# A change to a kernel

A Trainium2 kernel in Tile for eight cores. Each change is traced through the code before it is run; then its result is given, and at the end why.

## The inputs

From the reference program:

~~~python
D_MODEL = 1024
BATCH = 1
SEQ = 256
DEPTH = 1
MEM_LEN = 256
EPS = 1e-5
GLA_HEADS = 4
GLA_WIDTH_V = D_MODEL // 2
GLA_DV = GLA_WIDTH_V // GLA_HEADS
GLA_DK = GLA_DV // 2
GLA_WIDTH_K = GLA_HEADS * GLA_DK
GLA_GATE_RANK = 16
GLA_TAU = 16.0
GLA_CHUNK = 64
SGU_WIDTH = D_MODEL // 2
SGU_GROUPS = 4
SGU_GROUP_DIM = SGU_WIDTH // SGU_GROUPS
SGU_CHUNK = 128
N_BRANCH = 2
OFF_Q = 0
OFF_K = OFF_Q + GLA_WIDTH_K
OFF_V = OFF_K + GLA_WIDTH_K
OFF_R = OFF_V + GLA_WIDTH_V
OFF_A = OFF_R + GLA_WIDTH_V
OFF_U = OFF_A + GLA_GATE_RANK
OFF_SV = OFF_U + SGU_WIDTH
OFF_G = OFF_SV + SGU_WIDTH
IN_COLS = OFF_G + N_BRANCH * D_MODEL
XATTN_HEADS = 4
XATTN_DH = D_MODEL // XATTN_HEADS
N_EXPERTS = 32
TOP_K = 4
D_FF_EXPERT = D_MODEL
SWIGLU_ALPHA = 1.702
SWIGLU_LIMIT = 7.0
MOE_BLOCK = 128
kernel_name = 'hybrid_gla_sgu_xattn_moe_layer'
~~~

The reference program's inputs, by name, type and shape, before any split over the cores:

~~~text
x: bfloat16 [1, 256, 1024]
mem: bfloat16 [1, 256, 1024]
norm_mix_g: bfloat16 [1, 1024]
w_in: bfloat16 [1, 1024, 4624]
gla_w_a2: bfloat16 [1, 16, 256]
gla_b_a: bfloat16 [1, 256]
gla_out_g: bfloat16 [1, 512]
sgu_norm_g: bfloat16 [1, 512]
sgu_norm_b: bfloat16 [1, 512]
sgu_w: bfloat16 [1, 4, 128, 128]
sgu_b: bfloat16 [1, 4, 128]
w_proj_a: bfloat16 [1, 512, 1024]
w_proj_b: bfloat16 [1, 512, 1024]
w_mix_out: bfloat16 [1, 1024, 1024]
norm_x_g: bfloat16 [1, 1024]
norm_mem_g: bfloat16 [1, 1024]
w_xq: bfloat16 [1, 1024, 1024]
w_xk: bfloat16 [1, 1024, 1024]
w_xv: bfloat16 [1, 1024, 1024]
w_xo: bfloat16 [1, 1024, 1024]
norm_ffn_g: bfloat16 [1, 1024]
w_router: bfloat16 [1, 1024, 32]
b_router: bfloat16 [1, 32]
w_e1: bfloat16 [1, 32, 1024, 2048]
b_e1: bfloat16 [1, 32, 2048]
w_e2: bfloat16 [1, 32, 1024, 1024]
b_e2: bfloat16 [1, 32, 1024]
norm_final_g: bfloat16 [1024]
~~~

## The kernel

This version passes the check below. Parts that the changes do not touch are left out, as marked.

~~~python
from concourse import mybir
import concourse.bass as bass
BF = mybir.dt.bfloat16
F32 = mybir.dt.float32
H = mybir.dt.float16
U8 = mybir.dt.uint8
I32 = mybir.dt.int32
AF = mybir.ActivationFunctionType
OP = mybir.AluOpType
AX = mybir.AxisListType
RG = [list(range(8))]
EPS = 1e-5
CAP = 64
LIM = 64
MORE = 192
NCHUNK = 15
DEPTH = 2.4
WARM = 11
def input_shard_spec():
    a8 = ("core_a", "core_b", "hbm")
    a4 = ("core_a", "core_b")
    return {
# ... lines 23 to 40 left out
def kernel(tc, ins, outs, dump=None):
    nc = tc.nc
    V, S, P, T, G = nc.vector, nc.scalar, nc.sync, nc.tensor, nc.gpsimd
    if dump is None:
        dump = lambda *a: None
    DEP = mybir.DependencyInfo(mybir.DependencyClass.Sync, mybir.DependencyReason.DATA)
    ORDER = mybir.DependencyInfo(mybir.DependencyClass.NoSync, mybir.DependencyReason.DATA)
    def after(later, earlier):
        tc.add_manual_dep(later.ins, earlier.ins.name, ORDER, reason="engine order")
        return later
    with tc.sbuf_pool(name="sb", bufs=1) as sb, \
            tc.tile_pool(name="wk", bufs=NCHUNK) as wkp, \
            tc.tile_pool(name="t4", bufs=3) as t4p, \
            tc.tile_pool(name="t1", bufs=5) as t1p, \
            tc.tile_pool(name="pw", bufs=1, space=bass.MemoryType.PSUM) as pwp, \
            tc.tile_pool(name="ps", bufs=7, space=bass.MemoryType.PSUM) as psp:
        def st(shape, dt, name):
            return sb.tile(shape, dt, name=name)
        def tb(shape, dt, name):
            return t4p.tile(shape, dt, name=name, tag="t4")
        def tm(shape, dt, name):
            return t1p.tile(shape, dt, name=name, tag="t1")
        def wc(shape, dt, name):
            return wkp.tile(shape, dt, name=name, tag="wc")
        cnt = [0]
        def ps(dt=F32):
            cnt[0] += 1
            return psp.tile([128, 512 if dt == F32 else 1024], dt, name=f"ps{cnt[0]}", tag="ps")
# ... lines 69 to 94 left out
        def act_set(name, after):
            tc.add_manual_dep(S.preload_act_table_set(name).ins, after.ins.name, DEP, reason="keep the table in place")
        def pl_(out, in_, us, depth=DEPTH):
            i = P.dma_start(out=out, in_=in_)
            ahead = 0.0
            for prev, d in reversed(paced):
                ahead += d
                if ahead >= depth:
                    tc.add_manual_dep(i.ins, prev.ins.name, DEP, reason="pace the loads")
                    break
            paced.append((i, us))
            return i
        def wcols(off, n):
            return win[:, bass.ds(off, n)].rearrange("(k p) f -> p k f", p=128)
        def kp(ap):
            return ap.rearrange("(k p) f -> p k f", p=128)
        xin = ins["x"][0]
        cxw = wc([128, 2, 2048], BF, "cx")
# ... lines 113 to 133 left out
        def gl_(out, in_):
            small.append(G.dma_start(out=out, in_=in_))
# ... lines 136 to 185 left out
        we2 = ins["w_e2"][0]
        chunks = {}
        W2Q = {}
        def load_chunk(key, w):
            t = wc([128, 8, 512], BF, f"w{key[0]}_{key[1]}_{key[2]}")
            src = w[key[1], :, key[2] * 512:(key[2] + 1) * 512].rearrange("(k p) f -> p k f", p=128)
            for i in range(4):
                pl_(t[:, i * 2:i * 2 + 2, :], src[:, i * 2:i * 2 + 2, :], 0.79)
            chunks[key] = t
        ucum = st([128, 128], BF, "ucum")
        cmask = st([128, 2, 128], U8, "cmask")
        def late_constants():
            V.tensor_scalar(ucum[:], utri[:], 1.0 / 16, None, op0=OP.mult)
            V.memset(ucum[0:64, 64:128], 0.0)
            for t in range(2):
                V.tensor_scalar(cmask[:, t, :], ucum[:], 0.0, None, op0=OP.is_gt)
        def rstd_small(ss, n, parts, cols, name):
            a = st([parts, cols], F32, name + "_a")
            V.tensor_scalar(a[:], ss, 1.0 / n, EPS, op0=OP.mult, op1=OP.add)
            r = st([parts, cols], F32, name + "_r")
            G.tensor_tensor(r[:], a[:], mhalf[0:parts, 0:cols], op=OP.pow)
            return r
        def warm(src, n):
            w = pwp.tile([128, 512], F32, name=f"warm{cnt[0]}", tag="warm")
            cnt[0] += 1
            for _ in range(n):
                T.matmul(w[:, 0:src.shape[-1]], lhsT=identh[:], rhs=src, start=True, stop=True)
        def warm_bf(src, n):
            w = pwp.tile([128, 512], F32, name=f"warm{cnt[0]}", tag="warm")
            cnt[0] += 1
            for _ in range(n):
                T.matmul(w[:], lhsT=onesf[:], rhs=src, start=True, stop=True)
        pool_rstd = []
        def norm_tile(src, t, square, scale, name, behind=None):
            ss = st([128, 1], F32, f"{name}_ss{t}")
            junk = tb([128, 1024], BF, f"{name}_junk{t}")
            if square is S:
                sq_ = S.activation(junk[:], src[:, t, :], AF.Square, accum_out=ss[:])
            else:
                sq_ = square.scalar_tensor_tensor(junk[:], src[:, t, :], 1.0, src[:, t, :], op0=OP.mult, op1=OP.mult, accum_out=ss[:])
            if behind is not None:
# ... lines 227 to 231 left out
            scale.tensor_scalar(hn[:], src[:, t, :], r[:], None, op0=OP.mult)
            return hn
        def transpose_tile(hn, t, g, hT, strided, behind=None):
            p_ = ps(H)
            pv = p_[:].rearrange("p (k c) -> p k c", k=8)
            for k in range(8):
                i = T.transpose(pv[:, k, :], hn[:, k::8] if strided else hn[:, k * 128:(k + 1) * 128], identh[:])
                if behind is not None:
                    after(i, behind)
            V.tensor_tensor(hT[:, 0:5, t * 128:(t + 1) * 128], pv[:, 0:5], g[:, 0:5].unsqueeze(2).to_broadcast([128, 5, 128]), op=OP.mult)
            for k in range(5, 8):
                S.activation(hT[:, k, t * 128:(t + 1) * 128], pv[:, k], AF.Copy, scale=g[:, k:k + 1])
# ... lines 244 to 258 left out
        def proj(out, w, rhs):
            for k in range(8):
                T.matmul(out, lhsT=w(k), rhs=rhs(k), start=(k == 0), stop=(k == 7))
        cc_trig = {}
        def gather(name, mine, pattern, every, sizes=None):
            with tc.collective(replica_groups=RG, shared_outs=[every], sems=1, stream=name) as cc:
                (recv,) = cc.sems
                inc = cc.remote_dma_broadcast_einops(every, mine, remote_sem=recv, repeat=pattern, sizes=sizes)
                cc_trig[name] = cc.last_trigger
                cc.wait_inc(recv, inc, acquire=[every])
        def alltoall(name, mine, every, pattern="R p S f -> S p R f"):
            with tc.collective(replica_groups=RG, shared_outs=[every], sems=1, stream=name) as cc:
                (recv,) = cc.sems
                inc = cc.remote_dma_broadcast_einops(every, mine, remote_sem=recv, rearrange=pattern)
                cc.wait_inc(recv, inc, acquire=[every])
        def exb(name):
            return st([128, 8, 256], H, name)
        psv = ps()
        for t in range(2):
# ... lines 278 to 377 left out
        for t in range(2):
            T.matmul(po[:, t * 128:(t + 1) * 128], lhsT=vt[:, t, :], rhs=att[:, t, :], start=True, stop=False, skip_group_check=True)
            for n in (1,) if t == 0 else (2, 3):
                T.matmul(po[:, n * 64:(n + 1) * 64], lhsT=sbf[:, n - 1, :], rhs=qin[:, n * 64:(n + 1) * 64], start=False, stop=True, skip_group_check=True)
        osq = tm([128, 256], BF, "osq")
# ... lines 383 to 413 left out
        pg = ps()
        for i, w in enumerate((w_ga, w_gb)):
            proj(pg[:, i * 256:(i + 1) * 256], lambda k: w[:, k, :], lambda k: hT[:, k, :])
        sgat = st([128, 2, 256], F32, "sgat")
# ... lines 418 to 435 left out
        def mem_transpose(behind):
            transpose_tile(mn0, 0, gmf, mT, True, behind)
            transpose_tile(mn1, 1, gmf, mT, True, behind)
        def mem_proj(mT):
            for j in range(2):
                pk2 = ps()
                proj(pk2[:, 0:256], lambda k: w_xk[:, k, j * 128:(j + 1) * 128], lambda k: mT[:, k, :])
                V.tensor_copy(kT[:, j, :], pk2[:, 0:256])
            pv2 = ps()
            for m in range(2):
                proj(pv2[:, m * 128:(m + 1) * 128], lambda k: mT[:, k, m * 128:(m + 1) * 128], lambda k: w_xv[:, k, :])
            S.activation(vm[:].rearrange("p m f -> p (m f)"), pv2[:, 0:256], AF.Copy)
# ... lines 448 to 460 left out
        def evict_by_owner(pt, dst, k0, natural, scale=1.0):
            for kk in range(2):
                src = pt[:, kk * 256:(kk + 1) * 256]
                if natural:
                    o = dst[:].rearrange("p s k (t a) -> p k t s a", t=2)[:, k0 + kk]
                    i = src.rearrange("p (t s a) -> p t s a", t=2, s=8)
                else:
                    o = dst[:, :, k0 + kk, :]
                    i = src.rearrange("p (s f) -> p s f", s=8)
                if kk:
                    V.tensor_scalar(o, i, scale, None, op0=OP.mult)
                else:
                    S.activation(o, i, AF.Copy, scale=scale)
        last_mm = [None]
        def row_split(name, w, act, natural, scale=1.0):
            part = tb([128, 8, 8, 32], H, name)
            for q in range(4):
                pt = ps()
                for kk in range(2):
                    k = q * 2 + kk
                    last_mm[0] = T.matmul(pt[:, kk * 256:(kk + 1) * 256], lhsT=w[:, k * 128:(k + 1) * 128], rhs=act[:], start=True, stop=True)
                evict_by_owner(pt, part, q * 2, natural, scale)
            return part
        def flat(part):
            return part[:].rearrange("p s k f -> p s (k f)")
        def warm_on(part, n):
            warm(part[:].rearrange("p s k f -> p (s k f)")[:, 0:512], n)
        def fold(slots, before):
            pt = ps()
            before(pt)
            for i, r in enumerate(slots):
                T.matmul(pt[:, 0:256], lhsT=identh[:], rhs=r, start=False, stop=(i == len(slots) - 1), skip_group_check=True)
            return pt
        def norm_T(name, pt, g, dt=H):
            sq = tm([128, 256], BF, name + "_sq")
# ... lines 496 to 506 left out
            V.tensor_tensor(h[:], hg_[:], r[:].unsqueeze(1).to_broadcast([128, 8, 32]), op=OP.mult)
            return h
        def norm_tok(name, pt, g):
            sq = tm([128, 256], BF, name + "_sq")
            S.activation(sq[:], pt[:, 0:256], AF.Square)
            xg_ = st([128, 8, 32], H, name + "_xg")
            V.tensor_tensor(xg_[:], pt[:, 0:256].rearrange("p (k f) -> p k f", k=8), g.unsqueeze(2).to_broadcast([128, 8, 32]), op=OP.mult)
            p2 = ps()
            for k in range(8):
                T.matmul(p2[0:32, 0:1], lhsT=sq[:, k * 32:(k + 1) * 32], rhs=onesf[:, 0:1], start=(k == 0), stop=(k == 7))
            l = st([32, 1], F32, name + "_l")
            S.activation(l[:], p2[0:32, 0:1], AF.Ln, scale=1.0 / 1024, bias=eps[0:32, :])
            r = st([32, 1], F32, name + "_r")
            S.activation(r[:], l[:], AF.Exp, scale=-0.5)
            return xg_, r
        def tok_layout(name, xg_, r, dt):
            o = st([32, 1024], dt, name)
            pt = ps(H)
            for k in range(8):
                T.transpose(pt[0:32, k * 128:(k + 1) * 128], xg_[:, k, :], identh[:])
            S.activation(o[:, 0:512], pt[0:32, 0:512], AF.Copy, scale=r[:])
            V.tensor_scalar(o[:, 512:1024], pt[0:32, 512:1024], r[:], None, op0=OP.mult)
            return o
        d1 = row_split("d1", w_mx, mT_, True, 0.5)
        e1 = exb("e1x")
        alltoall("e1x", flat(d1), e1[:])
        mem_transpose(last_mm[0])
        warm_on(d1, 4)
        def addx(pt):
            T.matmul(pt[:, 0:256], lhsT=ident[:], rhs=xoT[:], start=True, stop=False, skip_group_check=True)
        px1 = fold([e1[:, r, :] for r in range(8)], addx)
        hx = norm_T("n1", px1, gx)
        x1b = st([128, 256], F32, "x1b")
        V.tensor_copy(x1b[:], px1[:, 0:256])
        dump("x1b", x1b)
        hxa = oall
        gather("hxa", hx[:].rearrange("p k f -> p (k f)"), "R p f -> S p R f", hxa[:])
        mem_proj(mT)
        warm(e1[:, 0:2, :].rearrange("p r f -> p (r f)"), 2)
        hxv = hxa[:].rearrange("p r (k f) -> p r k f", k=8)
        x1h = st([128, 256], H, "x1h")
        x1l = st([128, 256], H, "x1l")
        V.tensor_copy(x1h[:], x1b[:])
        V.tensor_tensor(x1l[:], x1b[:], x1h[:], op=OP.subtract)
        qT = st([128, 2, 256], H, "qT")
        for j in range(2):
            pq2 = ps()
            proj(pq2[:, 0:256], lambda k: w_xq[:, k, j * 128:(j + 1) * 128], lambda k: hxv[:, :, k, :])
            if j:
                V.tensor_scalar(qT[:, j, :], pq2[:, 0:256], 1.0 / 16, None, op0=OP.mult)
            else:
                S.activation(qT[:, j, :], pq2[:, 0:256], AF.Copy, scale=1.0 / 16)
        nmx = st([128, 2], F32, "nmx")
        pe = tm([128, 2, 256], H, "pe")
        den = st([128, 2], F32, "den")
        pb = st([128, 2, 256], H, "pb")
        rden = st([128, 2], F32, "rden")
        pT = st([128, 2, 256], H, "pT")
        for t in range(2):
            psc = ps()
            for j in range(2):
                T.matmul(psc[:, 0:256], lhsT=qT[:, j, t * 128:(t + 1) * 128], rhs=kT[:, j, :], start=(j == 0), stop=(j == 1))
            V.tensor_reduce(nmx[:, t:t + 1], psc[:, 0:256], axis=AX.X, op=OP.max, negate=True)
            S.activation(pe[:, t, :], psc[:, 0:256], AF.Exp, bias=nmx[:, t:t + 1], accum_out=den[:, t:t + 1])
        for t in range(2):
            V.reciprocal(rden[:, t:t + 1], den[:, t:t + 1])
            V.tensor_scalar(pb[:, t, :], pe[:, t, :], rden[:, t:t + 1], None, op0=OP.mult)
            ppt = ps(H)
            for m in range(2):
                T.transpose(ppt[:, m * 128:(m + 1) * 128], pb[:, t, m * 128:(m + 1) * 128], identh[:])
            o = pT[:].rearrange("p m (t f) -> p t m f", t=2)[:, t]
            i = ppt[:, 0:256].rearrange("p (m f) -> p m f", m=2)
            (V.tensor_copy(o, i) if t == 0 else S.activation(o, i, AF.Copy))
        pox = ps()
        for m in range(2):
            T.matmul(pox[:, 0:256], lhsT=vm[:, m, :], rhs=pT[:, m, :], start=(m == 0), stop=(m == 1))
        oT = st([128, 256], H, "oT")
        V.tensor_copy(oT[:], pox[:, 0:256])
        d2 = row_split("d2", w_xo, oT, False)
        e2 = e1
        alltoall("e2x", flat(d2), e2[:])
        warm(oT[:], 2 * WARM)
        def addx1(pt):
            T.matmul(pt[:, 0:256], lhsT=identh[:], rhs=x1h[:], start=True, stop=False, skip_group_check=True)
            T.matmul(pt[:, 0:256], lhsT=identh[:], rhs=x1l[:], start=False, stop=False, skip_group_check=True)
        px2 = fold([e2[:, r, :] for r in range(8)], addx1)
        h2, r2 = norm_tok("n2", px2, gffn)
        pl = ps()
        for k in range(8):
            T.matmul(pl[0:32, 0:32], lhsT=h2[:, k, :], rhs=w_r[:, k, :], start=(k == 0), stop=(k == 7))
        h2o = tok_layout("h2o", h2, r2, H)
        h2t = st([128, 2, 1024], H, "h2t")
        gather("h2t", h2o[:], "R (t a) f -> S (R a) t f", h2t[:], sizes={"t": 2})
        lg = st([32, 32], F32, "lg")
        V.scalar_tensor_tensor(lg[:], pl[0:32, 0:32], r2[:], b_r[:], op0=OP.mult, op1=OP.add)
        mx8 = st([32, 8], F32, "mx8")
        V.max(mx8[:], lg[:])
        nm8 = st([32, 1], F32, "nm8")
        V.tensor_scalar(nm8[:], mx8[:, 0:1], -1.0, None, op0=OP.mult)
        el = st([32, 32], F32, "el")
        S.activation(el[:], lg[:], AF.Exp, bias=nm8[:])
        es = st([32, 32], H, "es")
        V.scalar_tensor_tensor(es[:], lg[:], mx8[:, 3:4], el[:], op0=OP.is_ge, op1=OP.mult)
        esa = st([128, 2, 32], H, "esa")
        gather("esa", es[:], "R (t a) f -> S (R a) t f", esa[:], sizes={"t": 2})
        warm(e2[:, 0:2, :].rearrange("p r f -> p (r f)"), WARM)
        x2b = st([128, 256], F32, "x2b")
        V.tensor_copy(x2b[:], px2[:, 0:256])
        dump("x2b", x2b)
        gsum = st([32, 1], F32, "gsum")
        V.tensor_reduce(gsum[:], es[:], axis=AX.X, op=OP.add)
        V.reciprocal(gsum[:], gsum[:])
        gown = st([32, 32], H, "gown")
        V.tensor_scalar(gown[:], es[:], gsum[:], None, op0=OP.mult)
        pgo = ps(H)
        T.transpose(pgo[0:32, 0:32], gown[:], identh[0:32, 0:32])
        gownT = st([32, 32], H, "gownT")
        V.tensor_copy(gownT[:], pgo[0:32, 0:32])
        esv = esa[:]
        gl = st([128, 2, 4], F32, "gl")
        V.tensor_copy(gl[:], esv[:, :, bass.ds(pidv * 4, 4)])
        sel = st([128, 2, 4], BF, "sel")
        V.tensor_scalar(sel[:], gl[:], 0.0, None, op0=OP.is_gt)
        ppos = ps()
        T.matmul(ppos[:, 0:4], lhsT=ustr[:], rhs=sel[:, 0, :], start=True, stop=True)
        T.matmul(ppos[:, 4:8], lhsT=onesf[:], rhs=sel[:, 0, :], start=True, stop=False)
        T.matmul(ppos[:, 4:8], lhsT=ustr[:], rhs=sel[:, 1, :], start=False, stop=True)
        sela = st([128, 2, 32], BF, "sela")
        V.tensor_scalar(sela[:], esv, 0.0, None, op0=OP.is_gt)
        pcnt = ps()
        for t in range(2):
            T.matmul(pcnt[:, 0:32], lhsT=onesf[:], rhs=sela[:, t, :], start=(t == 0), stop=(t == 1))
        cmaxf = st([128, 1], F32, "cmaxf")
        V.tensor_reduce(cmaxf[:], pcnt[:, 0:32], axis=AX.X, op=OP.max)
        cmax = st([128, 1], I32, "cmax")
        V.tensor_copy(cmax[:], cmaxf[:])
        posm = st([128, 2, 4], F32, "posm")
        V.scalar_tensor_tensor(posm[:], ppos[:, 0:8].rearrange("p (t e) -> p t e", t=2), 1.0, sel[:], op0=OP.add, op1=OP.mult)
        V.tensor_scalar(posm[:], posm[:], -1.0, None, op0=OP.add)
        Sg = st([128, 2, 4 * CAP], H, "Sg")
        for t in range(2):
            V.tensor_tensor(Sg[:, t, :].rearrange("p (e s) -> p e s", e=4), iota[:].unsqueeze(1).to_broadcast([128, 4, CAP]),
                            posm[:, t, :].unsqueeze(2).to_broadcast([128, 4, CAP]), op=OP.is_equal)
        xg = tb([128, 8, 256], H, "xg")
        for q in range(4):
            pt = ps()
            for kk in range(2):
                k = q * 2 + kk
                for t in range(2):
                    T.matmul(pt[:, kk * 256:(kk + 1) * 256], lhsT=h2t[:, t, k * 128:(k + 1) * 128], rhs=Sg[:, t, :], start=(t == 0), stop=(t == 1))
            (V.tensor_copy if q % 2 else lambda o, i: S.activation(o, i, AF.Copy))(xg[:, q * 2:q * 2 + 2, :].rearrange("p k f -> p (k f)"), pt[:])
        gs = st([128, 2], F32, "gs")
        V.tensor_reduce(gs[:], esv, axis=AX.X, op=OP.add)
        V.tensor_scalar(gs[:], gs[:], 1.702, None, op0=OP.mult)
        V.reciprocal(gs[:], gs[:])
        gl2 = st([128, 2, 4], F32, "gl2")
        V.tensor_tensor(gl2[:], gl[:], gs[:].unsqueeze(2).to_broadcast([128, 2, 4]), op=OP.mult)
        SGg = st([128, 2, 4 * CAP], H, "SGg")
        for t in range(2):
            G.tensor_tensor(SGg[:, t, :].rearrange("p (e s) -> p e s", e=4), Sg[:, t, :].rearrange("p (e s) -> p e s", e=4),
                            gl2[:, t, :].unsqueeze(2).to_broadcast([128, 4, CAP]), op=OP.mult)
        pst = ps(H)
        for pr in range(2):
            for t in range(2):
                T.transpose(pst[:, pr * 256 + t * 128:pr * 256 + (t + 1) * 128], SGg[:, t, pr * 128:(pr + 1) * 128], identh[:])
        sgT = st([128, 2, 256], H, "sgT")
        V.tensor_copy(sgT[:].rearrange("p a b -> p (a b)"), pst[:, 0:512])
        selt = st([128, 2, 32], H, "selt")
        G.memset(selt[:], 0.0)
        for t in range(2):
            V.tensor_reduce(selt[:, t, t * 16:(t + 1) * 16], identh[:].rearrange("p (r a) -> p a r", a=16), axis=AX.X, op=OP.max)
        x2h = st([128, 256], H, "x2h")
        x2l = st([128, 256], H, "x2l")
        G.tensor_copy(x2h[:], x2b[:])
        G.tensor_tensor(x2l[:], x2b[:], x2h[:], op=OP.subtract)
        for pr in range(2):
            e0, e1_ = 2 * pr, 2 * pr + 1
            for e in (e0, e1_):
                for c in (0, 2, 1, 3):
                    load_chunk((1, e, c), we1)
            for e in (e0, e1_):
                load_chunk((2, e, 0), we2)
            if pr == 0:
                for e in (e0, e1_):
                    load_chunk((2, e, 1), we2)
            else:
                qt = [wc([128, 8, 512], BF, f"w2_{e}_1") for e in (e0, e1_)]
                for h in range(2):
                    for i, e in enumerate((e0, e1_)):
                        src = we2[e, :, 512 + h * 256:768 + h * 256].rearrange("(k p) f -> p k f", p=128)
                        for g0, g1 in ((0, 4), (4, 8)) if (h, i) != (1, 1) else ((0, 4), (4, 6), (6, 8)):
                            pl_(qt[i][:, g0:g1, h * 256:(h + 1) * 256], src[:, g0:g1, :], 0.1975 * (g1 - g0))
                chunks[(2, e0, 1)], chunks[(2, e1_, 1)] = qt
        ysb = tb([128, 2, 1024], H, "ysb")
        PIECES = ((0, 512), (512, 256), (768, 256))
        e3 = {}
        def a2a_tok(name, d, e):
            with tc.collective(replica_groups=RG, shared_outs=[e], sems=1, stream=name) as cc:
                (recv,) = cc.sems
                inc = cc.remote_dma_broadcast_einops(e, d, remote_sem=recv, rearrange="R (S a) t f -> S (R a) t f", sizes={"S": 8})
                cc.wait_inc(recv, inc, acquire=[e])
        def fold_tok(pt, e, n):
            return [T.matmul(pt, lhsT=selt[:, t, :], rhs=e[:, t, :], start=False, stop=(t == 1), skip_group_check=True) for t in range(2)]
        def combine_mm(pts, pr_, c0, n):
            return [T.matmul(pts[t][:, 0:n], lhsT=sgT[:, pr_, t * 128:(t + 1) * 128], rhs=ysb[:, pr_, c0:c0 + n], start=(pr_ == 0), stop=(pr_ == 1))
                    for t in range(2)]
        def combine(c0, n, pts):
            d3 = tm([128, 2, n], H, f"d3_{c0}") if n < 512 else tb([128, 2, n], H, f"d3_{c0}")
            e3[c0] = st([128, 2, n], H, f"e3_{c0}")
            evict = [V.tensor_copy(d3[:, t, :], pts[t][:, 0:n]) if t == (c0 < 768) else S.activation(d3[:, t, :], pts[t][:, 0:n], AF.Copy)
                     for t in range(2)]
            a2a_tok(f"e3_{c0}", d3[:], e3[c0][:])
            return evict
        def chain(insts):
            for i, j in zip(insts, insts[1:]):
                after(j, i)
        def inject(c0, n):
            pt = ps()
            T.matmul(pt[0:32, 0:n], lhsT=gownT[:], rhs=b2[:, c0:c0 + n], start=True, stop=False, skip_group_check=True)
            for k in range(n // 128):
                kk = c0 // 128 + k
                for x_ in (x2h, x2l):
                    T.matmul(pt[0:32, k * 128:(k + 1) * 128], lhsT=x_[:, kk * 32:(kk + 1) * 32], rhs=identh[:], start=False, stop=False, skip_group_check=True)
            return pt[0:32, 0:n]
        class Output:
            def __init__(self, tag, cols, al, resx):
                self.tag, self.cols, self.al, self.resx = tag, cols, al, resx
                self.ss = st([32, len(cols)], F32, "ss" + tag)
                self.xg = tb([32, 1024], H, "xg" + tag)
            def square(self, i, p):
                n = self.cols[i][1]
                junk = tm([32, 512], BF, f"sq{i}{self.tag}")
                return S.activation(junk[:, 0:n], p, AF.Square, accum_out=self.ss[:, i:i + 1])
            def send(self, i, p):
                c0, n = self.cols[i]
                x_ = V.tensor_tensor(self.xg[:, c0:c0 + n], p, grep[:, c0:c0 + n], op=OP.mult)
                gather(f"res{i}{self.tag}", self.xg[:, c0:c0 + n], "R (t a) f -> S (R a) t f", self.resx[:, :, c0:c0 + n], sizes={"t": 2})
                return x_
            def others(self):
                n = len(self.cols)
                self.rest = st([32, 1], F32, "rest" + self.tag)
                V.tensor_reduce(self.rest[:], self.ss[:, 0:n - 1], axis=AX.X, op=OP.add)
                V.tensor_scalar(self.rest[:], self.rest[:], 1.0 / 1024, EPS, op0=OP.mult, op1=OP.add)
            def finish(self):
                n, tag = len(self.cols), self.tag
                r = st([32, 1], F32, "r3" + tag)
                S.activation(r[:], self.ss[:, n - 1:n], AF.Ln, scale=1.0 / 1024, bias=self.rest[:])
                last = S.activation(r[:], r[:], AF.Exp, scale=-0.5)
                ra = st([128, 2], F32, "ra" + tag)
                gather("ra" + tag, r[:], "R (t a) f -> S (R a) t f", ra[:].unsqueeze(2), sizes={"t": 2})
                ob = self.al([128, 2, 1024], BF, "ob" + tag)
                for t, c0, n, q in ((0, 0, 512, P), (0, 512, 512, S), (1, 0, 1024, P)):
                    V.tensor_scalar(ob[:, t, c0:c0 + n], self.resx[:, t, c0:c0 + n], ra[:, t:t + 1], None, op0=OP.mult)
                    q.dma_start(out=outs[0][0, t * 128:t * 128 + 128, c0:c0 + n], in_=ob[:, t, c0:c0 + n])
                return last
        parts = Output("", PIECES, st, e1[:].rearrange("p (t r) f -> p t (r f)", t=2))
        for pr in range(2):
            acts = []
            for e in (2 * pr, 2 * pr + 1):
                ac = st([128, 8, CAP], H, f"ac{e}")
                banks = []
                for half in range(2):
                    ph = ps()
                    for j in range(8):
                        c = chunks[(1, e, half * 2 + j // 4)]
                        for k in range(8):
                            T.matmul(ph[:, j * CAP:(j + 1) * CAP], lhsT=c[:, k, (j % 4) * 128:(j % 4 + 1) * 128],
                                     rhs=xg[:, k, e * CAP:(e + 1) * CAP], start=(k == 0), stop=(k == 7))
                    banks.append(ph)
                def bias(half):
                    return b1[:, e, half * 8:half * 8 + 8].unsqueeze(2).to_broadcast([128, 8, CAP])
                gg = tm([128, 8, CAP], H, f"gg{e}")
                V.tensor_tensor(gg[:], banks[0][:].rearrange("p (j s) -> p j s", j=8), bias(0), op=OP.add)
                V.tensor_scalar(gg[:], gg[:], 7.0, None, op0=OP.min)
                sl = tm([128, 8, CAP], H, f"sl{e}")
                silu = S.activation(sl[:], gg[:], AF.Silu, scale=1.702)
                if e == 3:
                    act_set("natural_log_exp_and_others", silu)
                ll = tm([128, 8, CAP], H, f"ll{e}")
                V.tensor_tensor(ll[:], banks[1][:].rearrange("p (j s) -> p j s", j=8), bias(1), op=OP.add)
                V.tensor_scalar(ll[:], ll[:], 7.0, -7.0, op0=OP.min, op1=OP.max)
                V.scalar_tensor_tensor(ac[:], ll[:], 1.0, sl[:], op0=OP.add, op1=OP.mult)
                acts.append(ac)
            if pr == 1:
                x3 = [inject(0, 512)]
                x3b = inject(512, 512)
                x3 += [x3b[:, 0:256], inject(768, 256)]
                x3b = x3b[:, 256:512]
            for c0, n in ((0, 512), (512, 512)) if pr == 0 else PIECES:
                py = ps()
                order = []
                if c0 == 768:
                    pts = [ps(), ps()]
                for i, e in enumerate((2 * pr, 2 * pr + 1)):
                    order += [T.matmul(py[i * 64:(i + 1) * 64, 0:n], lhsT=acts[i][:, f, :], rhs=chunks[(2, e, c0 // 512)][:, f, c0 % 512:c0 % 512 + n],
                                       start=(f == 0), stop=(f == 7)) for f in range(8)]
                    if c0 == 768 and i == 0:
                        order += combine_mm(pts, 0, c0, n)
                if c0 == 512:
                    V.tensor_copy(ysb[:, pr, c0:c0 + n], py[:, 0:n])
                else:
                    S.activation(ysb[:, pr, c0:c0 + n], py[:, 0:n], AF.Copy)
                if pr == 1:
                    if c0 == 768:
                        order += fold_tok(x3[0], e3[0], 512)
                    else:
                        pts = [ps(), ps()]
                        combine_mm(pts, 0, c0, n)
                    order += combine_mm(pts, 1, c0, n)
                    evict = combine(c0, n, pts)
                    if c0 == 768:
                        order += fold_tok(x3[1], e3[512], 256)
                        chain(order)
        after(parts.square(0, x3[0]), evict[1])
        after(parts.send(1, x3[1]), evict[0])
        parts.square(1, x3[1])
        parts.send(0, x3[0])
        parts.others()
        fold_tok(x3[2], e3[768], 256)
        fold_tok(x3b, e3[768], 256)
        parts.square(2, x3[2])
        parts.send(2, x3b)
        last = parts.finish()
        x3s = wc([32, 1024], F32, "x3s")
        for (c0, n), p in zip(PIECES, x3):
            after(S.activation(x3s[:, c0:c0 + n], p, AF.Copy), last)
        most = nc.values_load(cmax[0:1, 0:1], min_val=0, max_val=256)
        with tc.If(most > LIM):
            iom = st([128, MORE], F32, "iom")
            G.iota(iom[:], pattern=[[1, MORE]], base=LIM, channel_multiplier=0, allow_small_or_imprecise_dtypes=True)
            acc = wc([128, 2, 1024], F32, "acc")
            V.memset(acc[:], 0.0)
            for e in range(4):
                So = tm([128, 2, MORE], H, f"So{e}")
                Go = tm([128, 2, MORE], H, f"Go{e}")
                for t in range(2):
                    V.tensor_scalar(So[:, t, :], iom[:], posm[:, t, e:e + 1], None, op0=OP.is_equal)
                    V.tensor_scalar(Go[:, t, :], So[:, t, :], gl2[:, t, e:e + 1], None, op0=OP.mult)
                xo_ = tb([128, 8, MORE], H, f"xo{e}")
                for k in range(8):
                    pt = ps()
                    for t in range(2):
                        T.matmul(pt[:, 0:MORE], lhsT=h2t[:, t, k * 128:(k + 1) * 128], rhs=So[:, t, :], start=(t == 0), stop=(t == 1))
                    V.tensor_copy(xo_[:, k, :], pt[:, 0:MORE])
                goT = tm([128, 2, 256], H, f"goT{e}")
                pt = ps(H)
                for b, n in ((0, 128), (1, MORE - 128)):
                    for t in range(2):
                        T.transpose(pt[0:n, b * 256 + t * 128:b * 256 + (t + 1) * 128], Go[:, t, b * 128:b * 128 + n], identh[:])
                    V.tensor_copy(goT[0:n, b, :], pt[0:n, b * 256:(b + 1) * 256])
                w1 = []
                for c in range(4):
                    w = wc([128, 8, 512], BF, f"o1_{e}_{c}")
                    P.dma_start(out=w[:], in_=we1[e, :, c * 512:(c + 1) * 512].rearrange("(k p) f -> p k f", p=128))
                    w1.append(w)
                ao = tb([128, 8, MORE], H, f"ao{e}")
                for j in range(8):
                    ph = []
                    for half_ in range(2):
                        pt = ps()
                        for k in range(8):
                            T.matmul(pt[:, 0:MORE], lhsT=w1[half_ * 2 + j // 4][:, k, (j % 4) * 128:(j % 4 + 1) * 128], rhs=xo_[:, k, :],
                                     start=(k == 0), stop=(k == 7))
                        ph.append(pt)
                    g_ = tm([128, MORE], H, f"og{e}_{j}")
                    V.tensor_scalar(g_[:], ph[0][:, 0:MORE], b1[:, e, j:j + 1], 7.0, op0=OP.add, op1=OP.min)
                    S.activation(g_[:], g_[:], AF.Silu, scale=1.702)
                    l_ = tm([128, MORE], H, f"ol{e}_{j}")
                    V.tensor_scalar(l_[:], ph[1][:, 0:MORE], b1[:, e, 8 + j:9 + j], 7.0, op0=OP.add, op1=OP.min)
                    V.tensor_scalar(l_[:], l_[:], -7.0, 1.0, op0=OP.max, op1=OP.add)
                    V.tensor_tensor(ao[:, j, :], l_[:], g_[:], op=OP.mult)
                yo = tb([128, 2, 1024], H, f"yo{e}")
                for c in range(2):
                    w = wc([128, 8, 512], BF, f"o2_{e}_{c}")
                    P.dma_start(out=w[:], in_=we2[e, :, c * 512:(c + 1) * 512].rearrange("(k p) f -> p k f", p=128))
                    for b, n in ((0, 128), (1, MORE - 128)):
                        pt = ps()
                        for f in range(8):
                            T.matmul(pt[0:n, :], lhsT=ao[:, f, b * 128:b * 128 + n], rhs=w[:, f, :], start=(f == 0), stop=(f == 7))
                        V.tensor_copy(yo[0:n, b, c * 512:(c + 1) * 512], pt[0:n, :])
                for t in range(2):
                    for c in range(2):
                        pt = ps()
                        for b, n in ((0, 128), (1, MORE - 128)):
                            T.matmul(pt[:], lhsT=goT[0:n, b, t * 128:(t + 1) * 128], rhs=yo[0:n, b, c * 512:(c + 1) * 512], start=(b == 0), stop=(b == 1))
                        V.tensor_tensor(acc[:, t, c * 512:(c + 1) * 512], acc[:, t, c * 512:(c + 1) * 512], pt[:], op=OP.add)
            d4 = tb([128, 2, 1024], H, "d4")
            V.tensor_copy(d4[:], acc[:])
            e4 = e1[:].rearrange("p (t r) f -> p t (r f)", t=2)
            a2a_tok("e4x", d4[:], e4)
            x4 = wc([32, 1024], F32, "x4")
            for c in range(2):
                pt = ps()
                for t in range(2):
                    T.matmul(pt[0:32, :], lhsT=selt[:, t, :], rhs=e4[:, t, c * 512:(c + 1) * 512], start=(t == 0), stop=(t == 1))
                V.tensor_tensor(x4[:, c * 512:(c + 1) * 512], x3s[:, c * 512:(c + 1) * 512], pt[0:32, :], op=OP.add)
            again = Output("o", ((0, 512), (512, 512)), wc, wc([128, 2, 1024], H, "resxo"))
            for i in range(2):
                again.square(i, x4[:, i * 512:(i + 1) * 512])
                again.send(i, x4[:, i * 512:(i + 1) * 512])
            again.others()
            again.finish()
~~~

## The check

Each version is built for the chip and then run in the instruction-level simulator with its race detector on. The run must end, and the outputs must be finite and agree with the reference within bounds. A version can fail by a data race, a semaphore race, a deadlock, NaN or inf, wrong values, a read of memory that it has not written, or a refusal by the build. The simulator fills memory that was never written with NaN and refuses most reads of bytes that still belong to an earlier tile. Tile gives a tile its slot at its first write; tiles of one tag take their slots in the order in which the code first writes them, while other ready work may be reordered; a deadlock over slots is found when the kernel is built.

## Change 1, to the kernel above

~~~diff
--- before.py
+++ after.py
@@ -710,13 +710,15 @@
         def combine_mm(pts, pr_, c0, n):
             return [T.matmul(pts[t][:, 0:n], lhsT=sgT[:, pr_, t * 128:(t + 1) * 128], rhs=ysb[:, pr_, c0:c0 + n], start=(pr_ == 0), stop=(pr_ == 1))
                     for t in range(2)]
-        def combine(c0, n, pts):
+        def combine(c0, n):
             d3 = tm([128, 2, n], H, f"d3_{c0}") if n < 512 else tb([128, 2, n], H, f"d3_{c0}")
             e3[c0] = st([128, 2, n], H, f"e3_{c0}")
+            pts = [ps(), ps()]
+            mm = combine_mm(pts, 0, c0, n) + combine_mm(pts, 1, c0, n)
             evict = [V.tensor_copy(d3[:, t, :], pts[t][:, 0:n]) if t == (c0 < 768) else S.activation(d3[:, t, :], pts[t][:, 0:n], AF.Copy)
                      for t in range(2)]
             a2a_tok(f"e3_{c0}", d3[:], e3[c0][:])
-            return evict
+            return mm, evict
         def chain(insts):
             for i, j in zip(insts, insts[1:]):
                 after(j, i)
@@ -792,31 +794,31 @@
                 x3b = inject(512, 512)
                 x3 += [x3b[:, 0:256], inject(768, 256)]
                 x3b = x3b[:, 256:512]
-            for c0, n in ((0, 512), (512, 512)) if pr == 0 else PIECES:
-                py = ps()
-                order = []
-                if c0 == 768:
-                    pts = [ps(), ps()]
-                for i, e in enumerate((2 * pr, 2 * pr + 1)):
-                    order += [T.matmul(py[i * 64:(i + 1) * 64, 0:n], lhsT=acts[i][:, f, :], rhs=chunks[(2, e, c0 // 512)][:, f, c0 % 512:c0 % 512 + n],
-                                       start=(f == 0), stop=(f == 7)) for f in range(8)]
-                    if c0 == 768 and i == 0:
-                        order += combine_mm(pts, 0, c0, n)
+            def w2_mm(py, i, c0, n):
+                return [T.matmul(py[i * 64:(i + 1) * 64, 0:n], lhsT=acts[i][:, f, :],
+                                 rhs=chunks[(2, 2 * pr + i, c0 // 512)][:, f, c0 % 512:c0 % 512 + n], start=(f == 0), stop=(f == 7)) for f in range(8)]
+            def w2_out(py, c0, n):
                 if c0 == 512:
                     V.tensor_copy(ysb[:, pr, c0:c0 + n], py[:, 0:n])
                 else:
                     S.activation(ysb[:, pr, c0:c0 + n], py[:, 0:n], AF.Copy)
-                if pr == 1:
-                    if c0 == 768:
-                        order += fold_tok(x3[0], e3[0], 512)
-                    else:
-                        pts = [ps(), ps()]
-                        combine_mm(pts, 0, c0, n)
-                    order += combine_mm(pts, 1, c0, n)
-                    evict = combine(c0, n, pts)
-                    if c0 == 768:
-                        order += fold_tok(x3[1], e3[512], 256)
-                        chain(order)
+            for c0, n in ((0, 512), (512, 512)) if pr == 0 else PIECES[:1]:
+                py = ps()
+                for i in range(2):
+                    w2_mm(py, i, c0, n)
+                w2_out(py, c0, n)
+            if pr == 1:
+                combine(0, 512)
+                pa_, pb_ = ps(), ps()
+                w2_mm(pa_, 0, 512, 256)
+                order = w2_mm(pa_, 1, 512, 256)
+                w2_out(pa_, 512, 256)
+                order += w2_mm(pb_, 0, 768, 256)
+                order += combine(512, 256)[0]
+                order += w2_mm(pb_, 1, 768, 256)
+                w2_out(pb_, 768, 256)
+                mm, evict = combine(768, 256)
+                chain(order + mm + fold_tok(x3[0], e3[0], 512) + fold_tok(x3[1], e3[512], 256))
         after(parts.square(0, x3[0]), evict[1])
         after(parts.send(1, x3[1]), evict[0])
         parts.square(1, x3[1])
~~~

### Trace

**Step 1. The hunks.**
- Hunk 1: `combine(c0, n)` now makes its own `pts = [ps(), ps()]` and emits `combine_mm` for `pr_` 0 and 1; it returns `mm, evict`. It touches two PSUM tiles of tag "ps", `d3`, `e3[c0]` and one stream name per call.
- Hunk 2: the piece loop becomes `w2_mm` and `w2_out`. For pr 0 the loop covers (0,512) and (512,512). For pr 1 it covers only `PIECES[:1]`, and the pieces at 512 and 768 are written out by hand with `pa_` and `pb_`. The TensorE chain is longer, and the fold of `x3[0]` moves behind the last combine.

**Step 2. Names and closures.** `w2_mm` reads `acts`, `chunks` and `pr` when it is called, inside the same trip of `for pr in range(2)`, so `acts` is that trip's list of two. The key `(2, 2 * pr + i, c0 // 512)` gives (2,2,0) and (2,3,0) for c0 = 0, then (2,2,1) and (2,3,1) for 512 and 768. `chunks[(2, e0, 1)], chunks[(2, e1_, 1)] = qt` supplies the last two. The columns are `c0 % 512` = 0 for 512 and 256 for 768, ending at 512 of 512. `evict`, used after the loop, comes from `mm, evict = combine(768, 256)`. No old call of `combine` with three arguments remains in the printed lines. The names resolve.

**Step 3. Is `ysb` written before each combine reads it?**
- pr 0: `w2_out(py, 0, 512)` on ScalarE and `w2_out(py, 512, 512)` on VectorE fill `ysb[:, 0, 0:1024]`.
- pr 1: `w2_out(py, 0, 512)` stands before `combine(0, 512)`; `w2_out(pa_, 512, 256)` writes 512:768 before `combine(512, 256)`; `w2_out(pb_, 768, 256)` writes 768:1024 before `combine(768, 256)`.

In every case the writer precedes the reader in the traced code, and Tile records the read after write. The read through `combine(512, 256)` stops at column 768, so it does not need `pb_`.

**Step 4. Accumulation flags.** Does opening `pb_` with expert 2, running other matmuls, and coming back with expert 3 lose a partial sum? `w2_mm(pb_, 0, ...)` writes partitions 0 to 63, and `w2_mm(pb_, 1, ...)` writes 64 to 127. The Trainium skill's PSUM page says that a starting matmul clears written-bits over its bank and only the 32-partition quadrants it writes, and that groups in different quadrants of a bank are independent. The combine matmuls between go to other tiles. Two live "ps" tiles have different slots, each 512 fp32 = 2 KiB = one bank.

In `combine`, tile t is started at `pr_ == 0` and completed at `pr_ == 1`. The order is p0t0, p0t1, p1t0, p1t1, each t in its own bank. The sums hold.

**Step 5. PSUM slots.** The pool has 7. The three `inject` tiles are first written before the pr 1 pieces and live to the end, which leaves 4: A, B, C, D. By first write:
- py(0) takes A; the two `pts` of `combine(0, 512)` take B and C; `pa_` takes D.
- `pb_` is the fifth. It needs A, free once `w2_out(py, 0, 512)` has read it; that depends only on the piece 0 matmuls.
- The `pts` of 512 need two slots, such as B and C, free after the evictions into `d3_0`.
- The `pts` of 768 need two more: D after `w2_out(pa_, ...)`, and the next one after an eviction of 512 or after `w2_out(pb_, ...)`.

`pa_, pb_ = ps(), ps()` creates `pb_` early, but its slot comes at its first write, which the code puts before `combine(512, 256)`. Every wait points backwards, so no slot cycle forms.

**Step 6. The chain against the dependencies.** The chain runs: `w2_mm(pa_, 1)` (8), `w2_mm(pb_, 0)` (8), the 512 combine (4), `w2_mm(pb_, 1)` (8), the 768 combine (4), fold `x3[0]` (2), fold `x3[1]` (2).

Could an early member need a later one? The 512 combine needs both halves of `pa_`: expert 2's half is outside the chain with nothing holding it behind, and expert 3's half is the chain's head. It also needs the slots of `combine(0, 512)`, whose matmuls and evictions are outside the chain and wait for no member. The 768 combine needs both halves of `pb_`, both earlier. The chain's order equals the code's order, and all members are TensorE instructions, so a no-sync edge suits them.

**Step 7. Weight loads.** The pr 1 `qt` loads go h = 0 for both experts, then h = 1. The new order consumes expert 2 and expert 3 at columns 0:256, then expert 2 and expert 3 at 256:512, the same order. The pr 1 tiles can take "wc" slots released by the pr 0 matmuls, which all precede the chain. No load waits for a chained instruction that itself waits for that load.

**Step 8. Staging tiles.** In "t4" (3 slots) the order stays `xg`, `ysb`, `d3_0`, then the `xg` tile of `parts`. That last one can take the slot of `xg`, done after the pr 1 first-layer matmuls. In "t1" (5 slots) the order stays gg, sl, ll of the experts, `d3_512`, `d3_768`, then the squares. `e3[c0]` keeps its three shapes. No staging tile is added.

**Step 9. Exchanges.** The streams are still `e3_0`, `e3_512`, `e3_768`, one call each with one semaphore. Is a receive buffer read too early after the move? `fold_tok(x3[0], e3[0], 512)` is emitted after `a2a_tok` for e3_0, whose `cc.wait_inc(recv, inc, acquire=[e])` names that buffer; the fold of `e3[512]` likewise. Moving the fold of `x3[0]` behind the 768 combine only makes a core send its 768 piece without waiting for e3_0. No core's send waits on a receive that waits on that send.

**Step 10. The tail.** For c0 = 768, `t == (c0 < 768)` makes t = 0 the VectorE copy and t = 1 the ScalarE one. So `evict[1]` is ScalarE, like `square(0)`, and `evict[0]` is VectorE, like `send(1)`. Both evictions precede these in code and need neither.

Does the square of `x3[0]` meet an unfinished fold? It reads the tile that `fold_tok` wrote earlier in the code, so a dependency is recorded. `x3[1]` and `x3b` share a bank. The later `fold_tok(x3b, e3[768], 256)` uses `start=False`, so it clears no bits, and Tile serializes different engines on one bank of one tensor. The reuse of `e1` as `resx` still comes only after every core's e3_0 has arrived.

**Step 11. Operands.** Each `w2_mm` takes an fp16 `acts` slice [128, 64] and a bf16 slice [128, n], n ≤ 512, and writes PSUM at partition 0 or 64; these are the operands of the removed lines. The evictions read PSUM on ScalarE and VectorE, which have access.

**Step 12. Weighing.** Nothing followed ends in a failure. The riskiest new access is the first write of `pb_` and of the `pts` of 512 while three injected tiles hold banks. It closes with `w2_out(py, c0, n)` and the evictions in `combine(0, 512)`, which free banks without waiting on any chained instruction. What remains is a scheduling effect not visible in these lines. The forecast is that the version passes.

Verdict before the run: it passes the check (chance of passing: 91 in 100).

### Result

The version passed the check.

## Why change 1 passed

A near version deadlocked:

~~~text
concourse.bass_interp.DeadlockException: Deadlock detected!
Core 0, ins I-1737, InstMatmult from kernel.py::711 deadlocked waiting for instruction I-1760, InstMatmult from kernel.py::801 to start in instruction I-1737
Core 0, ins I-1738, InstMatmult from kernel.py::711 deadlocked waiting for instruction I-1737, InstMatmult from kernel.py::711 to start in instruction I-1738
Core 0, ins I-1739, InstMatmult from kernel.py::711 deadlocked waiting for instruction I-1737, InstMatmult from kernel.py::711 to start in instruction I-1739
Core 0, ins I-1743, InstActivation from kernel.py::716 deadlocked waiting for instruction I-1739, InstMatmult from kernel.py::711 to complete in instruction I-1743
[cut]
~~~

From that version to this one:

~~~diff
--- before.py
+++ after.py
@@ -711,11 +711,13 @@
             return [T.matmul(pts[t][:, 0:n], lhsT=sgT[:, pr_, t * 128:(t + 1) * 128], rhs=ysb[:, pr_, c0:c0 + n], start=(pr_ == 0), stop=(pr_ == 1))
                     for t in range(2)]
-        def combine(c0, n, pts):
+        def combine(c0, n):
             d3 = tm([128, 2, n], H, f"d3_{c0}") if n < 512 else tb([128, 2, n], H, f"d3_{c0}")
             e3[c0] = st([128, 2, n], H, f"e3_{c0}")
+            pts = [ps(), ps()]
+            mm = combine_mm(pts, 0, c0, n) + combine_mm(pts, 1, c0, n)
             evict = [V.tensor_copy(d3[:, t, :], pts[t][:, 0:n]) if t == (c0 < 768) else S.activation(d3[:, t, :], pts[t][:, 0:n], AF.Copy)
                      for t in range(2)]
             a2a_tok(f"e3_{c0}", d3[:], e3[c0][:])
-            return evict
+            return mm, evict
         def chain(insts):
             for i, j in zip(insts, insts[1:]):
@@ -793,25 +795,29 @@
                 x3 += [x3b[:, 0:256], inject(768, 256)]
                 x3b = x3b[:, 256:512]
-            for c0, n in ((0, 512), (512, 512)) if pr == 0 else PIECES:
-                py = ps()
-                mms = []
-                if c0 == 768:
-                    pts = [ps(), ps()]
-                for i, e in enumerate((2 * pr, 2 * pr + 1)):
-                    mms += [T.matmul(py[i * 64:(i + 1) * 64, 0:n], lhsT=acts[i][:, f, :], rhs=chunks[(2, e, c0 // 512)][:, f, c0 % 512:c0 % 512 + n],
-                                     start=(f == 0), stop=(f == 7)) for f in range(8)]
+            def w2_mm(py, i, c0, n):
+                return [T.matmul(py[i * 64:(i + 1) * 64, 0:n], lhsT=acts[i][:, f, :],
+                                 rhs=chunks[(2, 2 * pr + i, c0 // 512)][:, f, c0 % 512:c0 % 512 + n], start=(f == 0), stop=(f == 7)) for f in range(8)]
+            def w2_out(py, c0, n):
                 if c0 == 512:
                     V.tensor_copy(ysb[:, pr, c0:c0 + n], py[:, 0:n])
                 else:
                     S.activation(ysb[:, pr, c0:c0 + n], py[:, 0:n], AF.Copy)
-                if pr == 1:
-                    if c0 != 768:
-                        pts = [ps(), ps()]
-                    sums = combine_mm(pts, 0, c0, n) + combine_mm(pts, 1, c0, n)
-                    evict = combine(c0, n, pts)
-                    if c0 == 512:
-                        order, between = mms[8:], sums
-                    elif c0 == 768:
-                        chain(order + mms[:8] + between + mms[8:] + sums + fold_tok(x3[0], e3[0], 512) + fold_tok(x3[1], e3[512], 256))
+            for c0, n in ((0, 512), (512, 512)) if pr == 0 else PIECES[:1]:
+                py = ps()
+                for i in range(2):
+                    w2_mm(py, i, c0, n)
+                w2_out(py, c0, n)
+            if pr == 1:
+                combine(0, 512)
+                pa_, pb_ = ps(), ps()
+                w2_mm(pa_, 0, 512, 256)
+                order = w2_mm(pa_, 1, 512, 256)
+                w2_out(pa_, 512, 256)
+                order += w2_mm(pb_, 0, 768, 256)
+                order += combine(512, 256)[0]
+                order += w2_mm(pb_, 1, 768, 256)
+                w2_out(pb_, 768, 256)
+                mm, evict = combine(768, 256)
+                chain(order + mm + fold_tok(x3[0], e3[0], 512) + fold_tok(x3[1], e3[512], 256))
         after(parts.square(0, x3[0]), evict[1])
         after(parts.send(1, x3[1]), evict[0])
~~~

The riskiest place is the order of the 512 combine and the first half of the 768 product, because `chain` adds no-sync TensorE edges with `after(j, i)`.

In the near version the trip at 512 issued its `sums` first, and only the next trip wrote `py` for 768. Yet `chain(order + mms[:8] + between + ...)` put those `sums` (`between`) behind `mms[:8]` of 768. The edge therefore pointed against code order. The message shows it: I-1737, a combine matmul, waits for I-1760, a second-layer matmul with a higher number, to start. I-1738 and I-1739 wait for I-1737, and the ScalarE eviction I-1743 waits for I-1739 to complete. The message does not print what holds I-1760. Likely it is the slot rule: first writes in code order puts `py` of 768 after the `pts` of 512.

Here `order += w2_mm(pb_, 0, 768, 256)` stands before `order += combine(512, 256)[0]`, and `pts` is made inside `combine`. Issue order, first-write order and chain order agree, so every edge points backwards. The rule comes from the code and the message.

The trace in hindsight. Step 6 decided it: "The chain's order equals the code's order", recounted as 8 + 8 + 4 + 8 + 4 + 2 + 2 = 36 matmuls, listed in the order in which they are issued. Step 5 covers the other half: the first write of `pb_` precedes the `pts` of 512, with 7 slots less 3 injected tiles leaving 4. The remaining doubt in step 12, a scheduling effect not visible in the lines, is settled for this build and simulator run. A run on a chip: not run.

To carry over. When manual same-engine order edges interleave matmuls from different loop trips, compare the chained list with the order in which the code issues those matmuls and first writes their PSUM tiles; an edge from a later instruction to an earlier one can deadlock.
